# A change to a kernel

A Trainium2 kernel in Tile for eight cores. Each change is traced through the code before it is run; then its result is given, and at the end why.

## The inputs

From the reference program:

~~~python
D_MODEL = 1024
BATCH = 1
SEQ = 512
DEPTH = 2
CHUNK = 64
N_MIXERS = 2
POOL_WINDOWS = (2, 4, 8, 16)
POOL_GROUPS = len(POOL_WINDOWS)
POOL_GW = D_MODEL // POOL_GROUPS
N_HEADS = 16
HEAD_DIM = D_MODEL // N_HEADS
LEFT_CHUNKS = 8
BAND_CHUNKS = LEFT_CHUNKS + 1
BAND = BAND_CHUNKS * CHUNK
REL_CLIP = 256
D_FF = 2816
CONV_W = 3
N_A = (DEPTH + 1) // 2
N_B = DEPTH // 2
EPS = 1e-6
kernel_name = "hybrid_pool_chunkattn_convffn"
_drawn_inputs = setup_float32
def setup_float32(seed: int = 0) -> dict:
    key = jax.random.key(0)
    ks = jax.random.split(key, 16)
    f32 = jnp.float32
    D, F = D_MODEL, D_FF
    nrm = lambda k, shape, s: jax.random.normal(k, shape, f32) * s
    return {
        "x": nrm(ks[0], (BATCH, SEQ, D), 1.0),
        "mix_norm": 1.0 + nrm(ks[1], (DEPTH, D), 0.02),
        "ffn_norm": 1.0 + nrm(ks[2], (DEPTH, D), 0.02),
        "pool_w": nrm(ks[3], (N_A, POOL_GROUPS, POOL_GW, POOL_GW), POOL_GW ** -0.5),
        "pool_b": nrm(ks[4], (N_A, D), 0.02),
        "pool_scale": 1.0 + nrm(ks[5], (N_A, D), 0.1),
        "attn_wqkv": nrm(ks[6], (N_B, D, 3 * D), D ** -0.5),
        "attn_q_norm": 1.0 + nrm(ks[7], (N_B, HEAD_DIM), 0.02),
        "attn_k_norm": 1.0 + nrm(ks[8], (N_B, HEAD_DIM), 0.02),
        "attn_rel_bias": nrm(ks[9], (N_B, N_HEADS, 2 * REL_CLIP + 1), 0.1),
        "attn_wo": nrm(ks[10], (N_B, D, D), D ** -0.5),
        "ffn_w_gate": nrm(ks[11], (DEPTH, D, F), D ** -0.5),
        "ffn_w_val": nrm(ks[12], (DEPTH, D, F), D ** -0.5),
        "ffn_conv_w": nrm(ks[13], (DEPTH, CONV_W, F), CONV_W ** -0.5),
        "ffn_conv_b": nrm(ks[14], (DEPTH, F), 0.02),
        "ffn_w_out": nrm(ks[15], (DEPTH, F, D), F ** -0.5),
    }
def setup_float32(seed=0):
    import zlib
    import numpy as np
    out = dict(_drawn_inputs(seed))
    spreads = {}
    factors = {'mix_norm': 3.529,
     'ffn_norm': 3.197,
     'pool_b': 2.811,
     'attn_q_norm': 8.0,
     'attn_k_norm': 8.0,
     'attn_rel_bias': 6.862,
     'ffn_conv_b': 4.829}
    for name, (base, spread) in spreads.items():
        noise = np.random.default_rng([zlib.crc32(name.encode()), seed]).standard_normal(out[name].shape)
        drawn = base * np.exp(spread * noise) if base else spread * noise
        out[name] = __import__('jax').numpy.asarray(drawn.astype(out[name].dtype))
    for name, factor in factors.items():
        out[name] = (out[name] * factor).astype(out[name].dtype)
    return out
def setup_inputs():
    return {k: jnp.asarray(v).astype(jnp.bfloat16) for k, v in setup_float32(0).items()}
~~~

## The kernel

This version passes the check below.

~~~python
import ml_dtypes
import numpy as np
import concourse.bass as bass
from concourse import mybir
BF = mybir.dt.bfloat16
HF = mybir.dt.float16
F32 = mybir.dt.float32
I32 = mybir.dt.int32
ACT = mybir.ActivationFunctionType
ALU = mybir.AluOpType
AX = mybir.AxisListType
G = [list(range(8))]
NB, TB, TS, HALO = 2, 256, 32, 16
W = HALO + TS
EPS = 1e-6
FT = [(0, 128), (128, 128), (256, 96)]
NCH = 4
def input_shard_spec():
    c = ("core_a", "core_b", "hbm")
    return {
        "attn_rel_bias": (None, c, None),
        "ffn_w_gate": (None, None, c),
        "ffn_w_val": (None, None, c),
        "ffn_conv_w": (None, None, c),
        "ffn_conv_b": (None, c),
        "ffn_w_out": (None, c, None),
    }
def _tables():
    win = np.zeros((8, NB * W, 4, NB * TS), np.float32)
    for r in range(8):
        for b in range(NB):
            for g, w in enumerate((2, 4, 8, 16)):
                for j in range(TS):
                    n = min(b * TB + r * TS + j + 1, w)
                    for i in range(n):
                        if j >= i:
                            row = b * TS + j - i
                        else:
                            row = NB * TS + (b if r else b - 1) * HALO + HALO + j - i
                        win[r, row, g, b * TS + j] += 1.0 / n
                    win[r, b * TS + j, g, b * TS + j] -= 1.0
    eye = np.eye(128, dtype=np.float32)
    blk = np.zeros((128, 128), np.float32)
    blk[:64, :64] = 1.0
    blk[64:, 64:] = 1.0
    const = np.concatenate([eye, eye[::-1], blk], axis=1).astype(np.float16)
    return win.reshape(8, NB * W, -1).astype(np.float16), const
class InOrder:
    def __init__(self, tc, eng):
        self.tc, self.eng = tc, eng
    def __getattr__(self, name):
        f = getattr(self.eng, name)
        def call(*args, **kw):
            r = f(*args, **kw)
            if hasattr(r, "ins"):
                self.tc.keep_in_program_order(r)
            return r
        return call
def kernel(tc, ins, outs):
    nc = tc.nc
    out = outs[0]
    with (
        tc.sbuf_pool(name="sb", bufs=1) as sb,
        tc.sbuf_pool(name="tmp", bufs=3) as tmp,
        tc.sbuf_pool(name="car", bufs=6) as car,
        tc.psum_pool(name="pg", bufs=3) as pg,
        tc.psum_pool(name="py", bufs=3) as py,
        tc.psum_pool(name="pz", bufs=2) as pz,
        tc.tile_pool(name="dr", bufs=1, space=bass.MemoryType.DRAM) as dr,
    ):
        _body(tc, nc, ins, out, sb, tmp, car, pg, py, pz, dr)
def _body(tc, nc, ins, out, sb, tmp, car, pg, py, pz, dr):
    PE, V, S = (InOrder(tc, e) for e in (nc.tensor, nc.vector, nc.scalar))
    P, SP = nc.gpsimd, nc.sync
    stt = V.scalar_tensor_tensor
    T = lambda shape, dt, name: sb.tile(shape, dt, name=name)
    pid = SP.partition_id()
    pida = nc.scalar.partition_id()
    win_np, const_np = _tables()
    win_d = nc.inline_tensor(win_np, name="t_win")
    const_d = nc.inline_tensor(const_np, name="t_const")
    cst = T([128, 384], HF, "cst")
    P.dma_start(out=cst[:], in_=const_d[:, :])
    idh, anti, blk = cst[:, 0:128], cst[:, 128:256], cst[:, 256:384]
    sel = idh[0:NB * W, 0:NB * TS]
    x = ins["x"]
    xt = T([NB * W, 1024], BF, "xt")
    xrows = x[0, :, :].rearrange("(b t) d -> b t d", b=NB)
    SP.dma_start(out=xt[0:NB * TS, :], in_=xrows[:, bass.ds(pid * TS, TS), :])
    S.dma_start(out=xt[NB * TS:NB * W, :], in_=xrows[:, bass.ds(((pida + 7) % 8) * TS + HALO, HALO), :])
    win = T([NB * W, 4, NB * TS], HF, "win")
    SP.dma_start(out=win[:].rearrange("p g t -> p (g t)"), in_=win_d[bass.ds(pid, 1), :, :].rearrange("o p c -> (o p) c"))
    prm = T([48, 128], BF, "prm")
    pw = T([128, 4, 2, 256], BF, "pw")
    S.dma_start(out=pw[:], in_=ins["pool_w"][0].rearrange("g (c p) d -> p g c d", p=128))
    S.preload_act_table_set("natural_log_exp_and_others")
    for r0, n, nm in ((0, 16, "mix_norm"), (32, 8, "pool_b"), (40, 8, "pool_scale"), (16, 16, "ffn_norm")):
        SP.dma_start(out=prm[r0:r0 + n, :], in_=ins[nm].rearrange("l (k p) -> (l k) p", p=128))
    prq = T([2, 128], BF, "prq")
    for i, n in enumerate(("attn_q_norm", "attn_k_norm")):
        src = ins[n][:, :]
        P.dma_start(
            out=prq[i:i + 1, :].rearrange("o (h d) -> o h d", h=2),
            in_=src.unsqueeze(1).to_broadcast([1, 2, 64]),
        )
    cwr = T([8, 352], BF, "cwr")
    P.dma_start(out=cwr[0:6, :], in_=ins["ffn_conv_w"].rearrange("l j f -> (l j) f"))
    P.dma_start(out=cwr[6:8, :], in_=ins["ffn_conv_b"][:, :])
    tab = T([2, 513], BF, "tab")
    P.dma_start(out=tab[:], in_=ins["attn_rel_bias"][0, :, :])
    eps = T([128, 1], F32, "eps")
    V.memset(eps[:], EPS)
    ones = T([128, 128], BF, "ones")
    V.memset(ones[:], 1.0)
    wg, wv, wo = [], [], []
    for l in range(2):
        wg.append(T([128, 8, 352], BF, f"wg{l}"))
        wv.append(T([128, 8, 352], BF, f"wv{l}"))
        wo.append(T([128, 3, 1024], BF, f"wo{l}"))
    def load_gv(l):
        SP.dma_start(out=wg[l][:], in_=ins["ffn_w_gate"][l].rearrange("(k p) f -> p k f", p=128))
        SP.dma_start(out=wv[l][:], in_=ins["ffn_w_val"][l].rearrange("(k p) f -> p k f", p=128))
    def load_wo(l, k):
        kn = 128 if k < 2 else 96
        SP.dma_start(out=wo[l][0:kn, k, :], in_=ins["ffn_w_out"][l, k * 128:k * 128 + kn, :])
    load_gv(0)
    wqkv = T([128, 8, 3, 128], BF, "wqkv")
    wat = T([128, 8, 1024], BF, "wat")
    def load_wat(gate, r0, r1):
        P.tensor_copy(wat[0:1, r0:r0 + 1, 0:1].rearrange("p i c -> p (i c)"), gate[:, 0:1])
        SP.dma_start(out=wat[:, r0:r1, :], in_=ins["attn_wo"][0, r0 * 128:r1 * 128, :].rearrange("(r p) d -> p r d", p=128))
    def load_0(gate):
        P.tensor_copy(wo[0][0:1, 0:3, 0:1].rearrange("p i c -> p (i c)"), gate)
        for k in range(3):
            load_wo(0, k)
        P.tensor_copy(wqkv[0:1, 0, :, 0:1].rearrange("p i c -> p (i c)"), gate)
        for i in (1, 0, 2):
            SP.dma_start(
                out=wqkv[:, :, i, :],
                in_=ins["attn_wqkv"][0, :, bass.ds(pid * 128 + i * 1024, 128)].rearrange("(k p) c -> p k c", p=128),
            )
        load_wat(gate, 0, 2)
    def gated_g1(gate):
        P.tensor_copy(wg[1][0:1, 0:3, 0:1].rearrange("p i c -> p (i c)"), gate)
        SP.dma_start(out=wg[1][:], in_=ins["ffn_w_gate"][1].rearrange("(k p) f -> p k f", p=128))
    def gated_v1(gate):
        P.tensor_copy(wv[1][0:1, 0:3, 0:1].rearrange("p i c -> p (i c)"), gate)
        SP.dma_start(out=wv[1][:], in_=ins["ffn_w_val"][1].rearrange("(k p) f -> p k f", p=128))
    def gated_o1(gate):
        P.tensor_copy(wo[1][0:1, 0:3, 0:1].rearrange("p i c -> p (i c)"), gate)
        for k in range(3):
            load_wo(1, k)
    hall = [[[T([128, 8, 4, TS], HF, f"hall{s}_{b}_{i}") for i in range(2)] for b in range(NB)] for s in range(3)]
    recv0 = [T([128, NCH, 8, 2 * TS], HF, f"recv0_{b}") for b in range(NB)]
    recv1 = [T([128, 2, 2, 8, 64], HF, f"recv1_{b}") for b in range(NB)]
    xrecv = [T([128, 8, TS], HF, f"xrecv{b}") for b in range(NB)]
    orecv = [T([128, 8, TS], HF, f"orecv{b}") for b in range(NB)]
    gath = [T([128, 2, 8, 128], BF, f"gath{b}") for b in range(NB)]
    kpad = [T([128, 512], HF, f"kp{h}") for h in range(2)]
    vpad = [T([128, 4, 128], HF, f"vp{h}") for h in range(2)]
    for h in range(2):
        P.memset(kpad[h][:], 0.0)
        P.memset(vpad[h][:], 0.0)
    shared = [t[:] for s in hall for l in s for t in l] + [t[:] for l in (recv0, recv1, xrecv, orecv, gath) for t in l]
    nsem = 6 * NB + NB * NCH + 4 * NB + NB + NB + 2 * NB + 1
    with tc.collective(replica_groups=G, shared_outs=shared, sems=nsem) as cc:
        sems = list(cc.sems)
        def xchg(dst, src, kind, pat):
            s = sems.pop(0)
            inc = cc.remote_dma_broadcast_einops(dst, src, remote_sem=s, **{kind: pat})
            cc.wait_inc(s, inc, acquire=[dst])
        def rstd_from(ps, shape, n, name, T=T):
            ln = T(shape, F32, name + "_ln")
            S.activation(ln[:], ps, ACT.Ln, bias=eps[0:shape[0], :], scale=1.0 / n)
            r = T(shape, F32, name + "_r")
            S.activation(r[:], ln[:], ACT.Exp, scale=-0.5)
            return r
        def norm_a(xr, g, name, scale=True):
            sq = tmp.tile([128, 8, TS], BF, name="nsq", tag="nsq")
            S.activation(sq[:], xr, ACT.Square)
            xg = tmp.tile([128, 8, TS], F32, name="nxg", tag="nxg")
            if scale:
                norm_xg((sq, xg, name), xr, g)
            return sq, xg, name
        def norm_xg(st_, xr, g, eng=V):
            eng.tensor_mul(st_[1][:], xr, g.unsqueeze(2).to_broadcast([128, 8, TS]))
        def norm_r(st_, between=None):
            sq, xg, name = st_
            ss = pz.tile([128, TS], F32, name="ss", tag="pz")
            for k in range(8):
                PE.matmul(ss[:], ones[:], sq[:, k, :], start=(k == 0), stop=(k == 7))
            if between:
                between()
            return rstd_from(ss[:], [128, TS], 1024, name)
        def norm_h(st_, r, dst, eng=V):
            sq, xg, name = st_
            for i in range(2):
                hb = T([128, 4, TS], HF, f"{name}_h{i}")
                eng.tensor_mul(hb[:], xg[:, 4 * i:4 * i + 4], r[:].unsqueeze(1).to_broadcast([128, 4, TS]))
                xchg(dst[i][:], hb[:], "repeat", "R p k t -> S p R k t")
        def norm_b(st_, dst):
            norm_h(st_, norm_r(st_), dst)
        def warm(n):
            wm = py.tile([128, 256], F32, name="wm", tag="py")
            for _ in range(n):
                PE.matmul(wm[:], idh, cst[:, 0:256], start=True, stop=True)
        st_cm = tc.sbuf_pool(name="st", bufs=1)
        st = st_cm.__enter__()
        T2 = lambda shape, dt, name: st.tile(shape, dt, name=name)
        sqx = T2([NB * W, 1024], BF, "sqx")
        ssx = T2([NB * W, 2], F32, "ssx")
        S.activation(sqx[:, 0:544], xt[:, 0:544], ACT.Square, accum_out=ssx[:, 0:1])
        stt(sqx[:, 544:], xt[:, 544:], 1.0, xt[:, 544:], ALU.mult, ALU.mult, accum_out=ssx[:, 1:2])
        sst = T2([NB * W, 1], F32, "sst")
        V.tensor_add(sst[:], ssx[:, 0:1], ssx[:, 1:2])
        rx = rstd_from(sst[:], [NB * W, 1], 1024, "rx")
        px = py.tile([128, 8, NB * TS], F32, name="px", tag="py")
        for k in range(8):
            PE.matmul(px[:, k, :], xt[:, k * 128:(k + 1) * 128], sel, start=True, stop=True)
        hx = T2([NB * W, 1024], HF, "hx")
        V.tensor_scalar_mul(hx[:, 0:768], xt[:, 0:768], rx[:])
        S.mul(hx[:, 768:], xt[:, 768:], rx[:])
        pp = pz.tile([128, 48], F32, name="pp", tag="pz")
        PE.matmul(pp[:], prm[:], idh[0:48, 0:48], start=True, stop=True)
        prT = T([128, 48], F32, "prT")
        V.tensor_copy(prT[:], pp[:])
        g_mix = [prT[:, 0:8], prT[:, 8:16]]
        g_ffn = [prT[:, 16:24], prT[:, 24:32]]
        p_b, p_s = prT[:, 32:40], prT[:, 40:48]
        pbs = T2([128, 8], F32, "pbs")
        V.tensor_mul(pbs[:], p_b, p_s)
        bs = lambda b: slice(b * TS, (b + 1) * TS)
        bc = lambda v: v.unsqueeze(2).to_broadcast([128, 8, TS])
        ph = [py.tile([128, 8, TS], F32, name="ph", tag="py") for b in range(NB)]
        for b in range(NB):
            for k in range(8):
                PE.matmul(ph[b][:, k, :], hx[:, k * 128:(k + 1) * 128], win[:, k // 2, bs(b)], start=True, stop=True)
        yb = [T2([128, 8, TS], HF, f"yb{b}") for b in range(NB)]
        xpb = [T2([128, 8, TS], F32, f"xpb{b}") for b in range(NB)]
        def pool_y(b):
            V.tensor_mul(yb[b][:], ph[b][:], bc(g_mix[0]))
        def pool_xpb(b):
            V.tensor_add(xpb[b][:], px[:, :, bs(b)], bc(pbs[:]))
        pool_y(0)
        pool_xpb(0)
        pool_y(1)
        x1, nrm = [], []
        def pool_mm(b):
            pm = pz.tile([128, 8, TS], F32, name="pm", tag="pz")
            for g in range(4):
                for d in range(2):
                    for c in range(2):
                        PE.matmul(pm[:, 2 * g + d, :], pw[:, g, c, d * 128:(d + 1) * 128], yb[b][:, 2 * g + c], start=(c == 0), stop=(c == 1))
            return pm
        def pool_x1(b, pm):
            tm = T2([128, 8, TS], F32, f"x1m{b}")
            V.tensor_mul(tm[:], pm[:], bc(p_s))
            xb = T([128, 8, TS], F32, f"x1_{b}")
            V.tensor_add(xb[:], tm[:], xpb[b][:])
            x1.append(xb)
            return xb
        pm0, pm1 = pool_mm(0), pool_mm(1)
        nA = norm_a(pool_x1(0, pm0)[:], g_ffn[0], "n0_0")
        pool_xpb(1)
        xb1 = pool_x1(1, pm1)
        warm(4)
        rA = norm_r(nA)
        norm_h(nA, rA, hall[0][0])
        nB = norm_a(xb1[:], g_ffn[0], "n0_1")
        warm(6)
        rB = norm_r(nB)
        norm_h(nB, rB, hall[0][1])
        st_cm.__exit__(None, None, None)
        cT = T([128, 4, 8], F32, "cT")
        pc = pz.tile([128, 4, 8], F32, name="pc", tag="pz")
        for ft, (f0, fn) in enumerate(FT):
            PE.matmul(pc[0:fn, ft, :], cwr[:, f0:f0 + fn], idh[0:8, 0:8], start=True, stop=True)
        PE.matmul(pc[:, 3, 0:2], prq[:], idh[0:2, 0:2], start=True, stop=True)
        V.tensor_copy(cT[:, 0:2, :], pc[:, 0:2, :])
        V.tensor_copy(cT[0:96, 2, :], pc[0:96, 2, :])
        V.tensor_copy(cT[:, 3, 1:2], pc[:, 3, 1:2])
        V.tensor_scalar_mul(cT[:, 3, 0:1], pc[:, 3, 0:1], 0.125)
        gq, gk = cT[:, 3, 0:1], cT[:, 3, 1:2]
        warm(10)
        S.preload_act_table_set("silu_and_others")
        load_0(hall[0][0][1][0:1, 0, 0, 0:3])
        rv = T([2, 640], BF, "rv")
        tc.keep_in_program_order(P.tensor_copy(rv[:, 0:255], tab[:, 512:513].to_broadcast([2, 255])))
        tc.keep_in_program_order(P.tensor_copy(rv[:, 255:639], tab[:, 129:513][:, ::-1]))
        P.memset(rv[:, 639:640], 0.0)
        rvd = dr.tile([2, 640], BF, name="rvd")
        SP.dma_start(out=rvd[:], in_=rv[:])
        bias = T([128, 2, 512], BF, "bias")
        src = rvd[0:2, 0:512]
        SP.dma_start(out=bias[:, :, 0:448], in_=bass.AP(src.tensor, src.offset, [[1, 128], [640, 2], [1, 448]]))
        src = rvd[0:2, 448:512]
        SP.dma_start(out=bias[0:64, :, 448:512], in_=bass.AP(src.tensor, src.offset, [[1, 64], [640, 2], [1, 64]]))
        P.memset(bias[64:128, :, 448:512], -1e30)
        late_cm = tc.sbuf_pool(name="late", bufs=1)
        late = late_cm.__enter__()
        T3 = lambda shape, dt, name: late.tile(shape, dt, name=name)
        acc = [[T([128, 2 + NB * TB], HF, f"a{l}_{ft}") for ft in range(3)] for l in range(2)]
        for l in range(2):
            for ft in range(3):
                P.memset(acc[l][ft][:, 0:2], 0.0)
        def gate_p(l, b, hsrc, ft, mid=None, at=4):
            f0, fn = FT[ft]
            gp = pg.tile([128, 8, TS], F32, name="gp", tag="pg")
            for k in range(8):
                if k == at and mid:
                    mid()
                PE.matmul(gp[0:fn], wg[l][:, k, f0:f0 + fn], hsrc[k // 4][:, :, k % 4, :], start=(k == 0), stop=(k == 7))
            return gp
        def gate_pair(l, b, hsrc):
            gps = [pg.tile([128, 8, TS], F32, name="gp", tag="pg") for ft in range(2)]
            for k0 in (0, 4):
                for ft in range(2):
                    f0, fn = FT[ft]
                    for k in range(k0, k0 + 4):
                        PE.matmul(gps[ft][0:fn], wg[l][:, k, f0:f0 + fn], hsrc[k // 4][:, :, k % 4, :], start=(k == 0), stop=(k == 7))
            return gps
        def gate_a(l, b, ft, gp, pool=False):
            fn = FT[ft][1]
            a = acc[l][ft][0:fn, b * TB:]
            gf = gp[0:fn].rearrange("p r t -> p (r t)")
            S.copy(a[:, 2:TB + 2], gf)
            c = car.tile([128, TB], F32, name="c", tag="c")
            if pool:
                P.tensor_scalar(c[0:fn], a[:, 2:TB + 2], cT[0:fn, ft, 3 * l + 2:3 * l + 3], cT[0:fn, ft, 6 + l:7 + l], ALU.mult, ALU.add)
                return c
            S.activation(c[0:fn], gf, ACT.Identity, bias=cT[0:fn, ft, 6 + l:7 + l], scale=cT[0:fn, ft, 3 * l + 2:3 * l + 3])
            return c
        def gate_pool(l, b, ft, gp):
            fn = FT[ft][1]
            a = acc[l][ft][0:fn, b * TB:]
            w = lambda j: cT[0:fn, ft, j:j + 1]
            S.copy(a[:, 2:TB + 2], gp[0:fn].rearrange("p r t -> p (r t)"))
            c = car.tile([128, TB], F32, name="c", tag="c")
            P.tensor_scalar(c[0:fn], a[:, 2:TB + 2], w(3 * l + 2), w(6 + l), ALU.mult, ALU.add)
            for j in (1, 0):
                t = tmp.tile([128, TB], F32, name="ct", tag="ct", bufs=1)
                P.tensor_scalar(t[0:fn], a[:, j:TB + j], w(3 * l + j), None, ALU.mult)
                P.tensor_add(c[0:fn], c[0:fn], t[0:fn])
            return c
        def gate_c(l, b, ft, c):
            fn = FT[ft][1]
            a = acc[l][ft][0:fn, b * TB:]
            w = lambda j: cT[0:fn, ft, j:j + 1]
            stt(c[0:fn], a[:, 1:TB + 1], w(3 * l + 1), c[0:fn], ALU.mult, ALU.add)
            stt(c[0:fn], a[:, 0:TB], w(3 * l), c[0:fn], ALU.mult, ALU.add)
        def gate_mm(l, b, hsrc, ft):
            c = gate_a(l, b, ft, gate_p(l, b, hsrc, ft))
            gate_c(l, b, ft, c)
            return c
        def silu(c, ft):
            S.activation(c[0:FT[ft][1]], c[0:FT[ft][1]], ACT.Silu)
        def val_p(l, b, hsrc, ft, mid=None):
            f0, fn = FT[ft]
            vp = pg.tile([128, 8, TS], F32, name="vp", tag="pg")
            for k in range(8):
                if k == 4 and mid:
                    mid()
                PE.matmul(vp[0:fn], wv[l][:, k, f0:f0 + fn], hsrc[k // 4][:, :, k % 4, :], start=(k == 0), stop=(k == 7))
            return vp
        def val_u(ft, c, vp):
            fn = FT[ft][1]
            u = car.tile([128, TB], HF, name="u", tag="u")
            V.tensor_mul(u[0:fn], c[0:fn], vp[0:fn].rearrange("p r t -> p (r t)"))
            return u
        def val_mm(l, b, hsrc, ft, c, mid=None):
            return val_u(ft, c, val_p(l, b, hsrc, ft, mid))
        def down0_half(us, c, i, fts, yo):
            d = 2 * c + i
            for ft in fts:
                fn = FT[ft][1]
                PE.matmul(yo[:, i, :], wo[0][0:fn, ft, d * 128:(d + 1) * 128], us[ft][0:fn, :], start=(ft == 0), stop=(ft == 2))
        def down0_mm(us, cs, mid=None):
            yos = [py.tile([128, 2, TB], F32, name="yo", tag="py") for c in cs]
            if len(cs) == 1:
                for i in range(2):
                    down0_half(us, cs[0], i, range(3), yos[0])
            else:
                for i in range(2):
                    for fts in ((0, 1), (2,)) if i == 0 else ((0, 1, 2),):
                        for c, yo in zip(cs, yos):
                            down0_half(us, c, i, fts, yo)
                    if i == 0 and mid:
                        mid()
            return yos
        def down0_send(b, c, yo, eng):
            eng(
                send0[b][:, c].rearrange("p s (k t) -> p k s t", k=2),
                yo[:].rearrange("p k (s t) -> p k s t", s=8),
            )
            xchg(recv0[b][:, c], send0[b][:, c], "rearrange", "R p S f -> S p R f")
        def down1_part(us, t, hf, fts, yo=None):
            if yo is None:
                yo = py.tile([128, 8, 64], F32, name="yo1", tag="py")
            for ft in fts:
                fn = FT[ft][1]
                w = wo[1][0:fn, ft, :].rearrange("p (s d) -> p s d", s=8)
                PE.matmul(yo[:], us[ft][0:fn, t * 128:(t + 1) * 128], w[:, :, hf * 64:hf * 64 + 64], start=(ft == 0), stop=(ft == 2))
            return yo
        def down1_send(b, t, hf, yo, eng):
            eng(send1[b][:, t, hf], yo[:])
            xchg(recv1[b][:, t, hf], send1[b][:, t, hf], "rearrange", "R p S f -> S p R f")
        def down1(b, us):
            engs = (V.tensor_copy, S.copy)
            yos = [down1_part(us, 0, hf, (0, 1)) for hf in range(2)]
            for hf in range(2):
                down1_send(b, 0, hf, down1_part(us, 0, hf, (2,), yos[hf]), engs[hf])
            for hf in range(2):
                down1_send(b, 1, hf, down1_part(us, 1, hf, (0, 1, 2)), engs[hf])
        def finish_a(b, t):
            t1 = T3([128, 2, 4, 64], HF, f"ft1_{b}_{t}")
            V.tensor_add(t1[:], recv1[b][:, t, :, 0:4, :], recv1[b][:, t, :, 4:8, :])
            t2 = T3([128, 2, 2, 64], HF, f"ft2_{b}_{t}")
            V.tensor_add(t2[:], t1[:, :, 0:2, :], t1[:, :, 2:4, :])
            return t2
        def finish(b, t, split=False, t2=None, eng=V.tensor_copy):
            fin = T([128, 2, 64], BF, f"fin{b}_{t}")
            fo = [None, None]
            for hf in range(2):
                if split or hf == 0:
                    fo[hf] = pz.tile([128, 2, 64], F32, name="fo", tag="pz")
                else:
                    fo[hf] = fo[0]
                o = fo[hf][:, hf]
                PE.matmul(o, xrecv[b][:, 4 * t:4 * t + 4, :].rearrange("p r t -> p (r t)"), idh[:, hf * 64:hf * 64 + 64], start=True, stop=False)
                for r in range(2 if t2 else 8):
                    PE.matmul(o, idh, t2[:, hf, r, :] if t2 else recv1[b][:, t, hf, r, :], start=False, stop=(r == (1 if t2 else 7)))
                if split:
                    V.tensor_copy(fin[:, hf], o)
                    xchg(gath[b][:, t, :, hf * 64:hf * 64 + 64], fin[:, hf], "repeat", "R p f -> S p R f")
            if not split:
                eng(fin[:], fo[0][:])
                xchg(gath[b][:, t], fin[:].rearrange("p h f -> p (h f)"), "repeat", "R p f -> S p R f")
            t0 = b * TB + t * 128
            SP.dma_start(out=out[0, t0:t0 + 128, :], in_=gath[b][:, t].rearrange("p r f -> p (r f)"))
        def reduce_mm(b, red, cs, src=None):
            n, src = (4, src) if src else (8, recv0[b])
            for c in cs:
                for r in range(n):
                    PE.matmul(red[:, 2 * c:2 * c + 2, :].rearrange("p k t -> p (k t)"), idh, src[:, c, r, :], start=(r == 0), stop=(r == n - 1))
        def new_red():
            return pz.tile([128, 8, TS], F32, name="red", tag="pz")
        def reduce_add(b, red, name):
            xn = T([128, 8, TS], F32, name)
            V.tensor_add(xn[:], red[:], x1[b][:])
            return xn
        def qk_mm(b, hsrc, i, mid=None, square=True, at=4):
            sq = T3([128, TB], BF, f"qsq{b}_{i}")
            qk = pg.tile([128, 8, TS], F32, name="qk", tag="pg")
            for k in range(8):
                if k == at and mid:
                    mid()
                PE.matmul(qk[:], wqkv[:, k, i, :], hsrc[k // 4][:, :, k % 4, :], start=(k == 0), stop=(k == 7))
            if square:
                qk_sq(qk, sq)
            return qk, sq
        def qk_sq(qk, sq):
            S.activation(sq[:], qk[:].rearrange("p r t -> p (r t)"), ACT.Square)
        def qss_mm(sq):
            ss = pz.tile([128, TB], F32, name="qss", tag="pz")
            PE.matmul(ss[:], blk, sq[:], start=True, stop=True)
            return ss
        def qss_ln(b, i, ss):
            ln = T3([128, TB], F32, f"qln{b}_{i}")
            S.activation(ln[:], ss[:], ACT.Ln, bias=eps[:], scale=1.0 / 64)
            return ln
        def qss_exp(b, i, ln):
            r = T3([128, TB], F32, f"qr{b}_{i}")
            S.activation(r[:], ln[:], ACT.Exp, scale=-0.5)
            return r
        def v_mm(hsrc, k0=0, upto=8, vt=None):
            if vt is None:
                vt = py.tile([128, 8, TS], F32, name="vt", tag="py")
            for k in range(k0, upto):
                PE.matmul(vt[:], wqkv[:, k, 2, :], hsrc[k // 4][:, :, k % 4, :], start=(k == 0), stop=(k == 7))
            return vt
        def v_copy(b, vt):
            vs = T([128, TB], HF, f"vs{b}")
            S.copy(vs[:], vt[:].rearrange("p r t -> p (r t)"))
            return vs
        def v_tr(b, vs, defer=False):
            vv = py.tile([128, 2, 128], HF, name="vv", tag="py")
            for t in range(2):
                PE.transpose(vv[:, t, :], vs[:, t * 128:(t + 1) * 128], idh)
            def copies():
                for h in range(2):
                    V.tensor_copy(vpad[h][:, 2 * b:2 * b + 2, h * 64:h * 64 + 64], vv[:, :, h * 64:h * 64 + 64])
            if defer:
                return copies
            copies()
        def k_norm(b, qk, r, h):
            hs = slice(h * 64, h * 64 + 64)
            kf = qk[:].rearrange("p r t -> p (r t)")
            stt(kpad[h][hs, b * TB:(b + 1) * TB], kf[hs, :], gk[hs, :], r[hs, :], ALU.mult, ALU.mult)
        def q_norm(b, qk, r):
            qn = T3([128, TB], HF, f"qn{b}")
            stt(qn[:], qk[:].rearrange("p r t -> p (r t)"), gq, r[:], ALU.mult, ALU.mult)
            return qn
        def score_mm(b, h, t, qn):
            i = 2 * b + t
            n = (i + 1) * 128
            onpy = h and (t or b)
            sc = (py if onpy else pg).tile([128, 512], F32, name="sc", tag="py" if onpy else "pg")
            PE.matmul(sc[:, 0:n], anti, bias[:, h, 512 - n:512], start=True, stop=False)
            PE.matmul(sc[:, 0:n], qn[:, t * 128:(t + 1) * 128], kpad[h][:, 0:n], start=False, stop=True)
            return sc
        def score_exp(b, h, t, sc, pr):
            n = (2 * b + t + 1) * 128
            mx = score_max(b, h, t, sc)
            return score_e(b, h, t, sc, mx, pr)
        def score_max(b, h, t, sc):
            mx = T([128, 1], F32, f"mx{b}_{h}_{t}")
            V.reduce_max(mx[:], sc[:, 0:(2 * b + t + 1) * 128], axis=AX.X, negate=True)
            return mx
        def score_e(b, h, t, sc, mx, pr):
            n = (2 * b + t + 1) * 128
            sm = T([128, 1], F32, f"sm{b}_{h}_{t}")
            S.activation(pr[:, t, 0:n], sc[:, 0:n], ACT.Exp, bias=mx[:], accum_out=sm[:])
            return sm
        def recip(b, h, t, sm):
            rc = T([128, 1], F32, f"rc{b}_{h}_{t}")
            V.reciprocal(rc[:], sm[:])
            return rc
        def diags(b, h, sms, dg, between=None):
            rcs = [recip(b, h, t, sms[t]) for t in range(2)]
            if between:
                between()
            for t in range(2):
                V.tensor_scalar_mul(dg[:, t, :], idh, rcs[t][:])
        def diag(b, h, t, sm, dg, eng=V):
            rc = recip(b, h, t, sm)
            eng.tensor_scalar_mul(dg[:, t, :], idh, rc[:])
        def p_tr(b, h, pr, dg, pt, defer=False, on=None):
            nk = 2 * b + 2
            pps = []
            for kk in range(0, nk, 2):
                pp_ = py.tile([128, 2, 256], F32, name="ptp", tag="py")
                for j in range(2):
                    for t in range(2):
                        if kk + 2 == nk and j == 1 and t == 0:
                            continue
                        PE.matmul(pp_[:, j, t * 128:(t + 1) * 128], pr[:, t, (kk + j) * 128:(kk + j + 1) * 128], dg[:, t, :], start=True, stop=True)
                pps.append((kk, pp_))
            def copies():
                for kk, pp_ in pps:
                    if kk + 2 == nk:
                        e0, e1 = on if on else (S.copy, S.copy) if defer else (V.tensor_copy, V.tensor_copy)
                        e0(pt[:, kk, :], pp_[:, 0, :])
                        e1(pt[:, kk + 1, 128:256], pp_[:, 1, 128:256])
                    else:
                        S.copy(pt[:, kk:kk + 2, :], pp_[:])
            if defer:
                return copies
            copies()
        def pv_mm(b, h, pt, po):
            nk = 2 * b + 2
            for kk in range(nk):
                q0 = 128 if kk == nk - 1 else 0
                PE.matmul(
                    po[:, q0:TB], vpad[h][:, kk, :], pt[:, kk, q0:TB],
                    start=(h == 0 and kk == 0), stop=(h == 1 and kk == nk - 1),
                )
        def o_send(b, po):
            ob = T([128, 8, TS], HF, f"ob{b}")
            V.tensor_copy(ob[:].rearrange("p s t -> p (s t)"), po[:])
            xchg(orecv[b][:], ob[:], "rearrange", "R p S f -> S p R f")
        def wo_mm(b, pa, ds):
            for d in ds:
                for r in range(8):
                    PE.matmul(pa[:, d, :], wat[:, r, d * 128:(d + 1) * 128], orecv[b][:, r, :], start=(r == 0), stop=(r == 7))
        def x3_add(b, pa):
            xn = T([128, 8, TS], F32, f"x3_{b}")
            V.tensor_add(xn[:], pa[:], x2[b][:])
            return xn
        def x3_send(b, xn):
            x3b = T([128, 8, TS], HF, f"x3b{b}")
            P.tensor_copy(x3b[:], xn[:])
            xchg(xrecv[b][:], x3b[:], "rearrange", "R p S f -> S p R f")
        def new_p(b):
            nk = 2 * b + 2
            return [
                (T3([128, 2, nk * 128], HF, f"p{b}_{h}"), T3([128, 2, 128], HF, f"dg{b}_{h}"), T3([128, nk, 256], HF, f"pt{b}_{h}"))
                for h in range(2)
            ]
        h0, h1, h2 = hall
        send0 = [T([128, NCH, 8, 2 * TS], HF, f"send0_{b}") for b in range(NB)]
        send1 = [T3([128, 2, 2, 8, 64], HF, f"send1_{b}") for b in range(NB)]
        x2 = [None, None]
        x3 = [None, None]
        def up(l, b, hsrc):
            cs = [gate_mm(l, b, hsrc, 0), gate_mm(l, b, hsrc, 1)]
            silu(cs[0], 0)
            cs.append(gate_mm(l, b, hsrc, 2))
            silu(cs[1], 1)
            silu(cs[2], 2)
            return cs
        def gate(l, b, ft):
            return gate_a(l, b, ft, gate_p(l, b, hall[2 * l][b], ft))
        gps = gate_pair(0, 0, h0[0])
        c0 = gate_a(0, 0, 0, gps[0])
        gate_c(0, 0, 0, c0)
        c1 = gate_a(0, 0, 1, gps[1])
        gate_c(0, 0, 1, c1)
        silu(c0, 0)
        c2 = gate(0, 0, 2)
        uA = [val_mm(0, 0, h0[0], 0, c0)]
        silu(c1, 1)
        gate_c(0, 0, 2, c2)
        uA.append(val_mm(0, 0, h0[0], 1, c1))
        silu(c2, 2)
        uA.append(val_mm(0, 0, h0[0], 2, c2))
        for cs in ((0, 1), (2,), (3,)):
            for c, yo in zip(cs, down0_mm(uA, cs)):
                down0_send(0, c, yo, S.copy)
        load_wat(recv0[0][0:1, 3, 0, 0:3], 2, 5)
        half0 = T3([128, NCH, 4, 2 * TS], HF, "half0")
        for c in range(NCH):
            V.tensor_add(half0[:, c], recv0[0][:, c, 0:4], recv0[0][:, c, 4:8])
        c0 = gate(0, 1, 0)
        S.preload_act_table_set("natural_log_exp_and_others")
        gp1 = gate_p(0, 1, h0[1], 1)
        red = new_red()
        reduce_mm(0, red, range(4), half0)
        x2[0] = reduce_add(0, red, "x2_0")
        n1 = norm_a(x2[0][:], g_mix[1], "n1_0", False)
        norm_xg(n1, x2[0][:], g_mix[1], P)
        gate_c(0, 1, 0, c0)
        c1 = gate_a(0, 1, 1, gp1, True)
        gp2 = gate_p(0, 1, h0[1], 2)
        r1 = norm_r(n1)
        c2 = gate_a(0, 1, 2, gp2, True)
        norm_h(n1, r1, h1[0])
        gate_c(0, 1, 1, c1)
        gate_c(0, 1, 2, c2)
        S.preload_act_table_set("silu_and_others")
        cB = [c0, c1, c2]
        for ft in range(3):
            silu(cB[ft], ft)
        S.preload_act_table_set("natural_log_exp_and_others")
        uB = [val_mm(0, 1, h0[1], ft, cB[ft]) for ft in range(3)]
        load_wat(h1[0][1][0:1, 0, 0, 0:3], 5, 8)
        gated_g1(h1[0][1][0:1, 0, 0, 0:3])
        pA, pB = new_p(0), new_p(1)
        kA, sqk = qk_mm(0, h1[0], 1)
        ssk = []
        qA, sqq = qk_mm(0, h1[0], 0, lambda: ssk.append(qss_mm(sqk)), False, 6)
        lkA = qss_ln(0, 1, ssk[0])
        qk_sq(qA, sqq)
        rkA = qss_exp(0, 1, lkA)
        ssq = []
        yos = down0_mm(uB, (0, 1), lambda: ssq.append(qss_mm(sqq)))
        rqA = qss_exp(0, 0, qss_ln(0, 0, ssq[0]))
        k_norm(0, kA, rkA, 0)
        qnA = q_norm(0, qA, rqA)
        k_norm(0, kA, rkA, 1)
        down0_send(1, 0, yos[0], S.copy)
        down0_send(1, 1, yos[1], S.copy)
        (yo2,) = down0_mm(uB, (2,))
        down0_send(1, 2, yo2, S.copy)
        scA = [[None, None], [None, None]]
        mxA = [[None, None], [None, None]]
        smA = [[None, None], [None, None]]
        def sA(h, t):
            scA[h][t] = score_mm(0, h, t, qnA)
        def mA(h, t):
            mxA[h][t] = score_max(0, h, t, scA[h][t])
        def eA(h, t):
            smA[h][t] = score_e(0, h, t, scA[h][t], mxA[h][t], pA[h][0])
        HT = ((0, 0), (0, 1), (1, 0), (1, 1))
        for h, t in HT:
            sA(h, t)
            mA(h, t)
            eA(h, t)
        (yo3,) = down0_mm(uB, (3,))
        down0_send(1, 3, yo3, S.copy)
        diags(0, 0, smA[0], pA[0][1])
        vt = v_mm(h1[0])
        vsA = v_copy(0, vt)
        diags(0, 1, smA[1], pA[1][1])
        p_tr(0, 0, *pA[0], on=(S.copy, S.copy))
        red = new_red()
        reduce_mm(1, red, (0, 1))
        v_tr(0, vsA)
        p_tr(0, 1, *pA[1], on=(S.copy, S.copy))
        reduce_mm(1, red, (2, 3))
        x2[1] = reduce_add(1, red, "x2_1")
        n1 = norm_a(x2[1][:], g_mix[1], "n1_1", False)
        norm_xg(n1, x2[1][:], g_mix[1], P)
        poA = pz.tile([128, TB], F32, name="po", tag="pz")
        pv_mm(0, 0, pA[0][2], poA)
        pv_mm(0, 1, pA[1][2], poA)
        o_send(0, poA)
        paA = pz.tile([128, 8, TS], F32, name="pa", tag="pz")
        warm(6)
        r1 = norm_r(n1)
        warm(3)
        wo_mm(0, paA, range(8))
        warm(6)
        norm_h(n1, r1, h1[1])
        x3[0] = x3_add(0, paA)
        n2 = norm_a(x3[0][:], g_ffn[1], "n2_0", False)
        norm_xg(n2, x3[0][:], g_ffn[1], P)
        r2 = []
        def n2_0():
            r2.append(norm_r(n2))
            norm_h(n2, r2[0], h2[0])
            x3_send(0, x3[0])
        kB, sqk = qk_mm(1, h1[1], 1, n2_0)
        ssk = []
        qB, sqq = qk_mm(1, h1[1], 0, lambda: ssk.append(qss_mm(sqk)), False, 5)
        lkB = qss_ln(1, 1, ssk[0])
        qk_sq(qB, sqq)
        rkB = qss_exp(1, 1, lkB)
        vt = v_mm(h1[1], 0, 5)
        ssq = qss_mm(sqq)
        v_mm(h1[1], 5, 8, vt)
        rqB = qss_exp(1, 0, qss_ln(1, 0, ssq))
        k_norm(1, kB, rkB, 0)
        k_norm(1, kB, rkB, 1)
        qnB = q_norm(1, qB, rqB)
        vsB = v_copy(1, vt)
        gated_v1(h2[0][1][0:1, 0, 0, 0:3])
        gated_o1(h2[0][1][0:1, 0, 0, 0:3])
        scB = [[None, None], [None, None]]
        mxB = [[None, None], [None, None]]
        smB = [[None, None], [None, None]]
        def sB(h, t):
            scB[h][t] = score_mm(1, h, t, qnB)
        def mB(h, t):
            mxB[h][t] = score_max(1, h, t, scB[h][t])
        def eB(h, t):
            smB[h][t] = score_e(1, h, t, scB[h][t], mxB[h][t], pB[h][0])
        gp0 = gate_p(1, 0, h2[0], 0)
        c0 = gate_pool(1, 0, 0, gp0)
        gp1 = gate_p(1, 0, h2[0], 1, lambda: [sB(h, t) for h, t in HT], 2)
        for h, t in HT:
            mB(h, t)
        vcop = v_tr(1, vsB, True)
        for h, t in HT:
            eB(h, t)
        c1 = gate_a(1, 0, 1, gp1, True)
        gp2 = gate_p(1, 0, h2[0], 2)
        diags(1, 0, smB[0], pB[0][1])
        vcop()
        cps = p_tr(1, 0, *pB[0], defer=True, on=(V.tensor_copy, V.tensor_copy))
        diags(1, 1, smB[1], pB[1][1])
        c2 = gate_a(1, 0, 2, gp2, True)
        cps()
        poB = pz.tile([128, TB], F32, name="po", tag="pz")
        p_tr(1, 1, *pB[1])
        def pv_both():
            pv_mm(1, 0, pB[0][2], poB)
            pv_mm(1, 1, pB[1][2], poB)
        vps = [val_p(1, 0, h2[0], 0, pv_both)]
        S.preload_act_table_set("silu_and_others")
        gate_c(1, 0, 1, c1)
        o_send(1, poB)
        gate_c(1, 0, 2, c2)
        cA = [c0, c1, c2]
        for ft in range(3):
            silu(cA[ft], ft)
        S.preload_act_table_set("natural_log_exp_and_others")
        paB = pz.tile([128, 8, TS], F32, name="pa", tag="pz")
        vps.append(val_p(1, 0, h2[0], 1))
        uA = [val_u(0, c0, vps[0]), val_u(1, c1, vps[1])]
        wo_mm(1, paB, range(8))
        x3[1] = x3_add(1, paB)
        n2 = norm_a(x3[1][:], g_ffn[1], "n2_1", False)
        norm_xg(n2, x3[1][:], g_ffn[1], P)
        vp2 = val_p(1, 0, h2[0], 2)
        r2 = norm_r(n2)
        uA.append(val_u(2, c2, vp2))
        norm_h(n2, r2, h2[1])
        S.preload_act_table_set("silu_and_others")
        x3_send(1, x3[1])
        down1(0, uA)
        ft2 = [finish_a(0, t) for t in range(2)]
        gps = gate_pair(1, 1, h2[1])
        cB = [gate_a(1, 1, 0, gps[0])]
        gate_c(1, 1, 0, cB[0])
        c1 = gate_a(1, 1, 1, gps[1])
        for t in range(2):
            finish(0, t, t2=ft2[t], eng=S.copy)
        gate_c(1, 1, 1, c1)
        cB.append(c1)
        silu(cB[0], 0)
        cB.append(gate_mm(1, 1, h2[1], 2))
        silu(cB[1], 1)
        silu(cB[2], 2)
        uB = [val_mm(1, 1, h2[1], 0, cB[0])]
        uB.append(val_mm(1, 1, h2[1], 1, cB[1]))
        uB.append(val_mm(1, 1, h2[1], 2, cB[2]))
        down1(1, uB)
        finish(1, 0)
        finish(1, 1, True)
        late_cm.__exit__(None, None, None)
~~~

## The check

Each version is built for the chip and then run in the instruction-level simulator with its race detector on. The run must end, and the outputs must be finite and agree with the reference within bounds. A version can fail by a data race, a semaphore race, a deadlock, NaN or inf, wrong values, a read of memory that it has not written, or a refusal by the build. The simulator fills memory that was never written with NaN and refuses most reads of bytes that still belong to an earlier tile. Tile gives a tile its slot at its first write; tiles of one tag take their slots in the order in which the code first writes them, while other ready work may be reordered; a deadlock over slots is found when the kernel is built. The race detector takes semaphore waits and drains, with what follows from them, as order. Queue order serves between TensorE's matmuls and transposes, except in the row-tile case below; on another engine it does not order a compute instruction's write after an earlier compute instruction's read, whatever the distance. It also counts as data races, when nothing orders them, two engines on one PSUM bank and 32-partition quadrant, reads included; two matmuls from different row tiles of one tiling mode into one bank and quadrant; and two Pool instructions in which different Q7 cores both read or both write the same 16 partitions, the cores being counted from each operand's start partition. A wait on an engine's compute instruction covers its earlier compute instructions. Most reads of SBUF or PSUM bytes last written under another tensor's name are refused, padding included.

## Change 1, to the kernel above

~~~diff
--- before.py
+++ after.py
@@ -78,6 +78,10 @@
     pida = nc.scalar.partition_id()
     win_np, const_np = _tables()
     win_d = nc.inline_tensor(win_np, name="t_win")
+    own_np = np.zeros((8, 128, 64), np.float16)
+    for r in range(8):
+        own_np[r, (r % 2) * 64:(r % 2) * 64 + 64, :] = np.eye(64)
+    own_d = nc.inline_tensor(own_np, name="t_own")
     const_d = nc.inline_tensor(const_np, name="t_const")
     cst = T([128, 384], HF, "cst")
     P.dma_start(out=cst[:], in_=const_d[:, :])
@@ -153,9 +157,9 @@
     hall = [[[T([128, 8, 4, TS], HF, f"hall{s}_{b}_{i}") for i in range(2)] for b in range(NB)] for s in range(3)]
     recv0 = [T([128, NCH, 8, 2 * TS], HF, f"recv0_{b}") for b in range(NB)]
     recv1 = [T([128, 2, 2, 8, 64], HF, f"recv1_{b}") for b in range(NB)]
-    xrecv = [T([128, 8, TS], HF, f"xrecv{b}") for b in range(NB)]
+    xrecv = [T([128, 8, 2, TS], HF, f"xrecv{b}") for b in range(NB)]
     orecv = [T([128, 8, TS], HF, f"orecv{b}") for b in range(NB)]
-    gath = [T([128, 2, 8, 128], BF, f"gath{b}") for b in range(NB)]
+    gath = [T([128, 2, 2, 8, 64], BF, f"gath{b}") for b in range(NB)]
     kpad = [T([128, 512], HF, f"kp{h}") for h in range(2)]
     vpad = [T([128, 4, 128], HF, f"vp{h}") for h in range(2)]
     for h in range(2):
@@ -288,6 +292,8 @@
         tc.keep_in_program_order(P.tensor_copy(rv[:, 0:255], tab[:, 512:513].to_broadcast([2, 255])))
         tc.keep_in_program_order(P.tensor_copy(rv[:, 255:639], tab[:, 129:513][:, ::-1]))
         P.memset(rv[:, 639:640], 0.0)
+        own = T([128, 64], HF, "own")
+        SP.dma_start(out=own[:], in_=own_d[bass.ds(pid, 1), :, :].rearrange("o p c -> (o p) c"))
         rvd = dr.tile([2, 640], BF, name="rvd")
         SP.dma_start(out=rvd[:], in_=rv[:])
         bias = T([128, 2, 512], BF, "bias")
@@ -398,8 +404,8 @@
                 yo = py.tile([128, 8, 64], F32, name="yo1", tag="py")
             for ft in fts:
                 fn = FT[ft][1]
-                w = wo[1][0:fn, ft, :].rearrange("p (s d) -> p s d", s=8)
-                PE.matmul(yo[:], us[ft][0:fn, t * 128:(t + 1) * 128], w[:, :, hf * 64:hf * 64 + 64], start=(ft == 0), stop=(ft == 2))
+                w = wo[1][0:fn, ft, hf * 512:hf * 512 + 512].rearrange("p (s d) -> p s d", s=8)
+                PE.matmul(yo[:], us[ft][0:fn, t * 128:(t + 1) * 128], w, start=(ft == 0), stop=(ft == 2))
             return yo
         def down1_send(b, t, hf, yo, eng):
             eng(send1[b][:, t, hf], yo[:])
@@ -420,23 +426,24 @@
         def finish(b, t, split=False, t2=None, eng=V.tensor_copy):
             fin = T([128, 2, 64], BF, f"fin{b}_{t}")
             fo = [None, None]
+            t0 = b * TB + t * 128
             for hf in range(2):
                 if split or hf == 0:
                     fo[hf] = pz.tile([128, 2, 64], F32, name="fo", tag="pz")
                 else:
                     fo[hf] = fo[0]
                 o = fo[hf][:, hf]
-                PE.matmul(o, xrecv[b][:, 4 * t:4 * t + 4, :].rearrange("p r t -> p (r t)"), idh[:, hf * 64:hf * 64 + 64], start=True, stop=False)
+                PE.matmul(o, xrecv[b][:, 4 * t:4 * t + 4, hf, :], own[:], start=True, stop=False)
                 for r in range(2 if t2 else 8):
                     PE.matmul(o, idh, t2[:, hf, r, :] if t2 else recv1[b][:, t, hf, r, :], start=False, stop=(r == (1 if t2 else 7)))
                 if split:
                     V.tensor_copy(fin[:, hf], o)
-                    xchg(gath[b][:, t, :, hf * 64:hf * 64 + 64], fin[:, hf], "repeat", "R p f -> S p R f")
+                    xchg(gath[b][:, t, hf], fin[:, hf], "repeat", "R p f -> S p R f")
+                    SP.dma_start(out=out[0, t0:t0 + 128, hf * 512:hf * 512 + 512], in_=gath[b][:, t, hf].rearrange("p r f -> p (r f)"))
             if not split:
                 eng(fin[:], fo[0][:])
-                xchg(gath[b][:, t], fin[:].rearrange("p h f -> p (h f)"), "repeat", "R p f -> S p R f")
-            t0 = b * TB + t * 128
-            SP.dma_start(out=out[0, t0:t0 + 128, :], in_=gath[b][:, t].rearrange("p r f -> p (r f)"))
+                xchg(gath[b][:, t], fin[:], "repeat", "R p h f -> S p h R f")
+                SP.dma_start(out=out[0, t0:t0 + 128, :], in_=gath[b][:, t].rearrange("p h r f -> p (h r f)"))
         def reduce_mm(b, red, cs, src=None):
             n, src = (4, src) if src else (8, recv0[b])
             for c in cs:
@@ -576,10 +583,11 @@
             xn = T([128, 8, TS], F32, f"x3_{b}")
             V.tensor_add(xn[:], pa[:], x2[b][:])
             return xn
-        def x3_send(b, xn):
-            x3b = T([128, 8, TS], HF, f"x3b{b}")
-            P.tensor_copy(x3b[:], xn[:])
-            xchg(xrecv[b][:], x3b[:], "rearrange", "R p S f -> S p R f")
+        def x3_send(b, xn, eng=P):
+            x3b = T([128, 4, 2, 2, TS], HF, f"x3b{b}")
+            for c in range(2):
+                eng.tensor_copy(x3b[:, :, c], xn[:].rearrange("p (h a) t -> p a h t", h=2))
+            xchg(xrecv[b][:], x3b[:].rearrange("p a c h t -> p (a c) h t"), "rearrange", "R p S h t -> S p R h t")
         def new_p(b):
             nk = 2 * b + 2
             return [
@@ -702,13 +710,12 @@
         warm(6)
         norm_h(n1, r1, h1[1])
         x3[0] = x3_add(0, paA)
-        n2 = norm_a(x3[0][:], g_ffn[1], "n2_0", False)
-        norm_xg(n2, x3[0][:], g_ffn[1], P)
+        n2 = norm_a(x3[0][:], g_ffn[1], "n2_0")
         r2 = []
         def n2_0():
             r2.append(norm_r(n2))
             norm_h(n2, r2[0], h2[0])
-            x3_send(0, x3[0])
+            x3_send(0, x3[0], V)
         kB, sqk = qk_mm(1, h1[1], 1, n2_0)
         ssk = []
         qB, sqq = qk_mm(1, h1[1], 0, lambda: ssk.append(qss_mm(sqk)), False, 5)
~~~

### Trace

1. The diff in order.
- `own_np`/`own_d`: a new inline DRAM table, [8,128,64] fp16.
- `xrecv` grows to [128,8,2,32], from 512 to 1024 bytes per partition. `gath` becomes [128,2,2,8,64], still 4096 bytes.
- `own`: a new fp16 tile of 128 bytes, loaded on SP by `pid`.
- `down1_part`: the columns of `wo[1]` for `hf` become one run of 512.
- `finish`: new stationary operand, new moving operand `own`, new exchange patterns and output DMAs. PSUM tag "pz" is unchanged.
- `x3_send`: `x3b` is [128,4,2,2,32], two copies, engine selectable.
- Layer 1, block 0: the norm multiply and the x3 copy move from Pool to Vector.

2. Column ownership. Is the new split consistent end to end? `w = wo[1][0:fn, ft, hf * 512:hf * 512 + 512]` viewed as (s d), s=8, gives d=64. Slot s of `yo` is column hf*512 + s*64 + d. `"R p S f -> S p R f"` sends slot s to core s. Core 0 owns columns 0..63 and 512..575. Core 3 owns 192..255 and 704..767. Core 7 owns 448..511 and 960..1023. `recv1[b][:, t, hf, r, :]` is then summed over senders, in `finish_a` or on PE, and no index there depends on the meaning of a column.

3. The residual. `xn` holds column k*128+p at [p,k,t]. `"p (h a) t -> p a h t"` with h=2 sets k = 4h + a, so `x3b[p,a,c,h,t] = xn[p,4h+a,t]` for c=0 and 1. Merging (a c) gives S = 2a + c, and the strides 128 and 64 elements make it one dim. Core 0 receives k=0 and k=4. Core 3 receives a=1: k=1 and k=5. Core 7 receives a=3: k=3 and k=7. Column 192 is k=1, p=64; column 704 is k=5, p=64; column 448 is k=3, p=64. So the odd cores need p=64..127 and the even ones p=0..63.

4. `own_np[r, (r % 2) * 64:(r % 2) * 64 + 64, :] = np.eye(64)` puts a one at p = (r%2)*64 + j in column j, zeros elsewhere. `own_d[bass.ds(pid, 1), ...]` picks row `pid` through the SP register also used for `win`. The matmul with lhsT `xrecv[b][:, 4t:4t+4, hf, :]` gives tokens r*32+t by 64 columns, column hf*512 + S*64 + j. That matches step 2 on both halves. Token order: block t=1 takes senders 4..7, hence tokens 128..255, as `t0` needs.

5. Is that stationary operand legal? It is 128 partitions by [4, step 64][32, step 1], 128 columns, no longer mergeable. The Trainium skill's SBUF page describes an operand as a start address with step/count pairs, partitions from dim 0 only; this stays inside a row of 512 elements. Both operands are fp16. K is 128, so one row tile. Whether the builder flattens a two-dim stationary operand is not printed; no line makes it illegal, but this access is the least supported one.

6. PSUM in `finish`. `o` is 64 fp32 columns of one bank. The hf=0 group closes with `stop` before the hf=1 group opens with `start=True` in the shared `fo`. Does the second clear damage the first? The PSUM page says only bits are cleared, and hf=0 accumulates no further, so its data stay.

7. `gath`. Non-split: fin [128,2,64] under `"R p h f -> S p h R f"` into [128,2,8,64]: sender R writes [h][64] at offsets h*512 + R*64. Output `(h r f)` is column h*512 + r*64 + f, exactly the owners of step 2. Split: dst `gath[b][:, t, hf]` is [128,8,64], and the DMA writes `hf * 512:hf * 512 + 512`. Its two output DMAs cover disjoint ranges totalling 1024 columns. Could the first output DMA race with the second exchange? It reads gath[:,1,0], while hf=1 arrives in gath[:,1,1], disjoint bytes. Each read follows its own `wait_inc(..., acquire=[dst])`.

8. Semaphores. Exchanges: hall 12, recv0 8, recv1 8, xrecv 2, orecv 2, gath 2+1+2=5. That is 37. `nsem` = 12+8+8+2+2+4+1 = 37. Moving the output DMA adds no collective semaphore, and every xchg pops its own.

9. Engines. `x3_send(1, ...)` on Pool makes two copies reading the same `xn` from partition 0. Each core reads the same 16 partitions in both, so no two different cores share a group. The copies write different c slices, and nothing in one is read by the other. On Vector, `norm_a` now emits the nxg multiply in program order after `x3_add`, and `norm_h` then reads it; Tile adds the waits. The operands have three free dims, which fit. Output to SBUF, fp32 in and fp16 out, is an ordinary cast.

10. Slots and deadlock. nxg first writes remain in the order n0_0, n0_1, n1_0, n1_1, n2_0, n2_1, three slots; n2_0 takes n0_1's, whose readers sent layer 0's block 1 long before. V's multiply awaits only `x3_add`, itself on V. The x3 copies need `x3[0]` only. No cycle appears. On Pool, the later gated copies lose predecessors.

11. `own`: first write is the SP DMA before `rvd`; first read is PE in `finish`, much later, under the same name, all 128x64 elements written. `xrecv` is fully written: eight senders times [2][32] per partition. `x3b` is complete after c=0 and 1.

12. Space, new total in bytes per partition, small tiles padded to 32.
- Parameters and constants to `ones`: 9984. FFN weights: 34816. `wqkv` and `wat`: 22528. hall: 24576.
- recv0, recv1, xrecv, orecv, gath: 8192+8192+2048+1024+8192 = 27648. kpad, vpad: 4096.
- rstd tiles and norm halves: 64+1536+3072 = 4672.
- prT, x1, cT, rv, bias, own, acc: 192+2048+128+1280+2048+128+6336 = 12160.
- fin, x2 and x3, vs, mx/sm/rc, ob, x3b, send0: 1024+4096+1024+768+1024+2048+8192 = 18176.
- sb is 158656.
- late: q tiles 11264, p sets 14336, send1 8192, half0 2048, finish_a 3072 = 38912 (st, smaller, is closed first).
- tmp 5632, car 9216.
The sum is 212416. The SBUF page gives 224 − 16 KiB, 212992. It fits by a few hundred bytes; the growth is 128+1024+1024 = 2176. A small unseen reserve would break this, but no printed line shows one.

13. Weighing. The permutation of columns closes in weights, residual, selector and output; ordering and counts close too. The remaining risks are build refusals: the two-dim stationary slice and the thin space margin. The riskiest new access is `xrecv[b][:, 4 * t:4 * t + 4, hf, :]`, whose bytes are all supplied by `"R p S h t -> S p R h t"`. The forecast is a pass.

Verdict before the run: it passes the check (chance of passing: 77 in 100).

### Result

The version was refused by the build.

~~~text
AssertionError: matmul: the stationary operand (lhsT) lowers to [[512, 128], [64, 4], [1, 32]], which must be a [K, M] pattern with exactly one free dimension (got 3 dims including the partition dim); slice or rearrange lhsT so its free dims merge (the compiler back end: "RHS AP can only have one free dimension")
~~~

## Trying a fix

The message refuses a matmul whose stationary operand lowers to [[512, 128], [64, 4], [1, 32]]. In `finish` that is `xrecv[b][:, 4 * t:4 * t + 4, hf, :]`: each row of `xrecv` has 8*2*32 = 512 elements, consecutive senders lie 2*32 = 64 apart, and one `hf` takes only 32 of those 64. The dims would merge only if the sender step were 32, so two free dims remain where one is allowed. The change set this off by declaring `xrecv` as [128, 8, 2, TS] and dropping the flattening rearrange. A repair can give each half its senders back to back. Placing the half before the sender, in the tile and in the receiving side of the exchange pattern, does this with no extra copy, space or semaphore. No other printed stationary operand has two unmergeable free dims.

~~~diff
--- before.py
+++ after.py
@@ -158,5 +158,5 @@
     recv0 = [T([128, NCH, 8, 2 * TS], HF, f"recv0_{b}") for b in range(NB)]
     recv1 = [T([128, 2, 2, 8, 64], HF, f"recv1_{b}") for b in range(NB)]
-    xrecv = [T([128, 8, 2, TS], HF, f"xrecv{b}") for b in range(NB)]
+    xrecv = [T([128, 2, 8, TS], HF, f"xrecv{b}") for b in range(NB)]
     orecv = [T([128, 8, TS], HF, f"orecv{b}") for b in range(NB)]
     gath = [T([128, 2, 2, 8, 64], BF, f"gath{b}") for b in range(NB)]
@@ -434,5 +434,5 @@
                     fo[hf] = fo[0]
                 o = fo[hf][:, hf]
-                PE.matmul(o, xrecv[b][:, 4 * t:4 * t + 4, hf, :], own[:], start=True, stop=False)
+                PE.matmul(o, xrecv[b][:, hf, 4 * t:4 * t + 4, :].rearrange("p r t -> p (r t)"), own[:], start=True, stop=False)
                 for r in range(2 if t2 else 8):
                     PE.matmul(o, idh, t2[:, hf, r, :] if t2 else recv1[b][:, t, hf, r, :], start=False, stop=(r == (1 if t2 else 7)))
@@ -588,5 +588,5 @@
             for c in range(2):
                 eng.tensor_copy(x3b[:, :, c], xn[:].rearrange("p (h a) t -> p a h t", h=2))
-            xchg(xrecv[b][:], x3b[:].rearrange("p a c h t -> p (a c) h t"), "rearrange", "R p S h t -> S p R h t")
+            xchg(xrecv[b][:], x3b[:].rearrange("p a c h t -> p (a c) h t"), "rearrange", "R p S h t -> S p h R t")
         def new_p(b):
             nk = 2 * b + 2
~~~

The slice now has sender step 32 and token step 1, so it merges into one run of 128 in the same token order. Each sender fills both halves at h*256 + R*32, so all 512 elements arrive. Sizes and the count of 37 exchanges stay. The risks left are the pattern with h before R, which `gath` also uses and the refused build had not reached, and the computed space margin of a few hundred bytes. A pass is likely. Chance of passing: 83 in 100.

The patched version passed the check.

The run confirms that the three hunks together cure the fault: the build accepts the operand, and the outputs agree with the reference in the simulator; it was not run on a chip. It bears out the exchange pattern with the half before the sender, and shows that space did not block the build. No copy, wait or part of the change is given up. No hunk was tested alone.

## Why change 1 failed

The deciding rule comes from the message: this stationary operand must be a `[K, M]` pattern with exactly one free dimension. The kernel before the change met it, because `xrecv[b][:, 4 * t:4 * t + 4, :]` was 128 contiguous elements in each partition and was flattened with `"p r t -> p (r t)"`. The added half axis came between sender and token and broke that run.

On a chip. The build refuses this version, so no program exists and nothing reaches a chip.

The trace in hindsight. Step 5 reached the deciding operand. It computed "[4, step 64][32, step 1], 128 columns, no longer mergeable" and then let it through with "no line makes it illegal", while calling it "the least supported one". It took the general operand form, a start address with step/count pairs, as enough for a stationary operand, where the builder asks for less freedom. Step 13 kept the doubt and still forecast a pass.

The printed code gave a warning: the removed line flattened its slice with `.rearrange("p r t -> p (r t)")`, and the other stationary operands, such as `qn[:, t * 128:(t + 1) * 128]` and `wat[:, r, d * 128:(d + 1) * 128]`, have one free dim. Several dims appear on moving operands, as in `hsrc[k // 4][:, :, k % 4, :]`. This was evidence, short of a printed rule.

The other doubt, the space margin in step 12, was no fault: the patched version keeps the same tile sizes and passes.

To carry over. When a change adds an axis to a buffer that feeds a matmul as lhsT without `perf_mode=DoubleRow`, write out the sliced steps and counts: the free dims must merge into one, each outer step equal to the inner step times the inner count.
